# A change to a kernel

A Trainium2 kernel in raw Bass. Each change is traced through the code before it is run; then its result is given, and at the end why.

## The inputs

From the reference program:

~~~python
D_MODEL = 1024
BATCH = 1
SEQ = 2048
DEPTH = 2
DEC_BATCH = 8
DEC_SEQ = 16
PAST_LEN = 256
CHUNK = 64
N_A_LAYERS = DEPTH // 2
N_B_LAYERS = DEPTH - N_A_LAYERS
CONV_WIDTH = 3
D_CONV = D_MODEL
N_HEADS = 16
HEAD_DIM = 64
D_ATTN = N_HEADS * HEAD_DIM
Q_BLOCK = 128
EPS = 1e-6
kernel_name = "yoco_shortconv_stickbreaking_step"
_drawn_inputs = setup_inputs
def setup_inputs(seed: int = 0) -> dict:
    key = jax.random.key(seed)
    ks = jax.random.split(key, 20)
    f32 = jnp.float32
    nrm = lambda k, shape, s: jax.random.normal(k, shape, f32) * s
    return {
        "x_prompt": nrm(ks[0], (BATCH, SEQ, D_MODEL), 1.0),
        "x_sample": nrm(ks[1], (DEC_BATCH, DEC_SEQ, D_MODEL), 1.0),
        "state_conv": nrm(ks[2], (N_A_LAYERS, DEC_BATCH, CONV_WIDTH - 1, D_CONV), 1.0),
        "cache_k": nrm(ks[3], (DEC_BATCH, PAST_LEN, N_HEADS, HEAD_DIM), 1.0),
        "cache_v": nrm(ks[4], (DEC_BATCH, PAST_LEN, N_HEADS, HEAD_DIM), 1.0),
        "a_norm_pre": 1.0 + nrm(ks[5], (N_A_LAYERS, D_MODEL), 0.02),
        "a_w_in": nrm(ks[6], (N_A_LAYERS, D_MODEL, 4 * D_CONV), D_MODEL ** -0.5),
        "a_conv_w": nrm(ks[7], (N_A_LAYERS, CONV_WIDTH, D_CONV), CONV_WIDTH ** -0.5),
        "a_w_out": nrm(ks[8], (N_A_LAYERS, D_CONV, D_MODEL), D_CONV ** -0.5),
        "a_norm_post": 1.0 + nrm(ks[9], (N_A_LAYERS, D_MODEL), 0.02),
        "kv_norm": 1.0 + nrm(ks[10], (D_MODEL,), 0.02),
        "w_k": nrm(ks[11], (D_MODEL, D_ATTN), D_MODEL ** -0.5),
        "w_v": nrm(ks[12], (D_MODEL, D_ATTN), D_MODEL ** -0.5),
        "b_norm_pre": 1.0 + nrm(ks[13], (N_B_LAYERS, D_MODEL), 0.02),
        "b_w_in": nrm(ks[14], (N_B_LAYERS, D_MODEL, 2 * D_ATTN), D_MODEL ** -0.5),
        "b_w_out": nrm(ks[15], (N_B_LAYERS, D_ATTN, D_MODEL), D_ATTN ** -0.5),
        "b_norm_post": 1.0 + nrm(ks[16], (N_B_LAYERS, D_MODEL), 0.02),
    }
def setup_inputs(seed=0):
    import zlib
    import numpy as np
    out = dict(_drawn_inputs(seed))
    spreads = {}
    factors = {'a_norm_post': 3.278, 'kv_norm': 2.886, 'b_norm_pre': 4.149, 'b_norm_post': 4.945}
    for name, (base, spread) in spreads.items():
        noise = np.random.default_rng([zlib.crc32(name.encode()), seed]).standard_normal(out[name].shape)
        drawn = base * np.exp(spread * noise) if base else spread * noise
        out[name] = __import__('jax').numpy.asarray(drawn.astype(out[name].dtype))
    for name, factor in factors.items():
        out[name] = (out[name] * factor).astype(out[name].dtype)
    return out
~~~

## The kernel

This version passes the check below. Parts that the changes do not touch are left out, as marked.

~~~python
import concourse.bass as bass
from concourse import mybir
from contextlib import ExitStack
import itertools
import numpy as np
F32 = mybir.dt.float32
F32R = mybir.dt.float32r
ALU = mybir.AluOpType
ACT = mybir.ActivationFunctionType
P = 128
D = 1024
KT = D // P
SEQ = 2048
NB, NQ = 8, 16
T = SEQ + NB * NQ
NT = T // P
PAST = 256
H, HD = 16, 64
SCALE = HD ** -0.5
EPS = 1e-6
CW = 3
GROUPS = [(0, 512), (512, 512), (1024, 384), (1408, 384), (1792, 384)]
NG = len(GROUPS)
QT = SEQ // P
QG = 4
NGQ = QT // QG
MASKED = -1e30
def nothing(*_):
    pass
def token_tiles(eng, first, second, third=nothing, slots=2):
    def step(j, k):
        at = lambda k: (j + k // slots, k % slots)
# ... lines 33 to 50 left out
def apart(eng, passed):
    eng.sem_inc(passed, 1)
# ... lines 53 to 55 left out
def make_tools(nc, ctx):
    def sb(name, shape, dt=F32):
        return ctx.enter_context(nc.sbuf_tensor(name, shape, dt))
    def pb(name, shape):
        return ctx.enter_context(nc.psum_tensor(name, shape, F32))
    sems = []
    def sem(name):
        sems.append(nc.alloc_semaphore(name))
        return sems[-1]
    def give_back():
        nc.clear_and_free_semaphores(sems)
        nc.all_engine_barrier()
    ctx.callback(give_back)
# ... lines 69 to 75 stand in the diff
        x_in = sb("n_x", [P, S, D])
        xs = sb("n_xs", [P, S, D])
        junk = sb("n_junk", [P, D])
        ss = sb("n_ss", [P, S])
# ... lines 80 to 85 left out
        eps_set, ident_loaded, consts_loaded = sem("n_eps_set"), sem("n_ident_loaded"), sem("n_consts_loaded")
        raw_loaded, gain_loaded, next_loaded = sem2("n_raw_loaded"), sem("n_gain_loaded"), sem("n_next_loaded")
        hi_ready, scaled, split = sem("n_w_hi"), sem("n_w_scaled"), sem("n_w_split")
        projected, passed, warm = sem("n_projected"), sem("n_passed"), sem("n_warm")
        HK = KT // 2
        raw, _, _, (gain, _) = room
        block = ctx.enter_context(nc.Block())
        @block.sync
        def _(sp):
            def load(j, s):
                sp.wait_ge(xs_ready[s], j)
                if is_sample(j, s, S):
                    src = x_sample
                else:
                    src = x_prompt[bass.ds((S * j + s) * P, P), :]
                sp.dma_start(x_in[:, s, :], src).then_inc(x_loaded[s], 16)
            for t in range(S):
                load(0, t)
                if t == 0:
                    sp.dma_start(ident[:, :], ident_in).then_inc(ident_loaded, 16)
            for m in range(2):
                sp.dma_start(raw[:, m, :, :], order[m][0](0)).then_inc(raw_loaded[m], 16)
# ... lines 108 to 111 left out
            for dst, src in consts:
                sp.dma_start(dst, src, allow_slow_non_contiguous=True).then_inc(consts_loaded, 16)
            sp.wait_ge(consts_loaded, 16 * len(consts))
        @block.gpsimd
        def _(pool):
            load_gains(pool, [gain], [gain_in], gain_loaded)
            pool.wait_ge(gain_loaded, 16)
            for s in range(2):
# ... lines 120 to 123 left out
                pool.dma_start(raw[:, s, :, :], order[2 + s][0](0)).then_inc(next_loaded, 16)
            pool.wait_ge(next_loaded, 32)
        @block.scalar
        def _(act):
            act.wait_ge(eps_set, 1)
            act.activation(std[:, 0:1], epsb[:, :], ACT.Sqrt).then_inc(warm, 1)
            act.wait_ge(warm, 1)
            def sums(j, s):
# ... lines 132 to 136 left out
                act.activation(std[:, s:s + 1], ss[:, s:s + 1], ACT.Sqrt, scale=1.0 / D,
                               bias=epsb[:, :]).then_inc(std_ready[s], 1)
            def high(j, s):
                t = S * j + s
                for h in range(2):
                    act.wait_ge(turned[h], t + 1 + S * h)
                    act.activation(xh[:, h * HK:(h + 1) * HK, bass.ds(t * P, P)], ps[:, h, :, :],
                                   ACT.Copy).then_inc(hi_done[h], 1)
            token_tiles(act, sums, high, slots=S)
        @block.vector
        def _(dve):
            dve.memset(epsb[:, :], EPS).then_inc(eps_set, 1)
            def scale(j, s):
# ... lines 150 to 153 left out
                dve.tensor_scalar(xs[:, s, :], x_in[:, s, :], rstd[:, s:s + 1], None,
                                  ALU.mult).then_inc(xs_ready[s], 1)
            def low(j, s):
                t = S * j + s
                at = bass.ds(t * P, P)
                for h in range(2):
                    half = slice(h * HK, (h + 1) * HK)
                    dve.wait_ge(hi_done[h], t + 1)
# ... lines 162 to 170 stand in the diff
            pe.wait_ge(ident_loaded, 16)
            def project_group(g, kt0, kt1):
                a, n = GROUPS[g]
                if kt0 == 0:
# ... lines 175 to 177 left out
                mm = project(pe, pg[g][:, 0:n], room[1][0], room[2][0], xh, xl, a, n, kt0, kt1)
                if kt1 == KT:
                    mm.then_inc(projected, 1)
            for t in range(NT):
                j, s = divmod(t, S)
                pe.wait_ge(xs_ready[s], j + 1)
                for h in range(2):
                    wait_past(pe, lo_done[h], t)
                    for i in range(HK):
                        kt = h * HK + i
                        mm = pe.transpose(ps[:, h, i, :], xs[:, s, kt * P:(kt + 1) * P], ident[:, :])
                    mm.then_inc(turned[h], 1)
# ... lines 190 to 195 left out
def stream_room(nc, ctx, tag, n_gains):
    new = lambda name, shape, dt=F32: ctx.enter_context(nc.sbuf_tensor(tag + name, shape, dt))
# ... lines 198 to 205 left out
    for tile, src in zip(gains, sources):
# ... lines 207 to 255 left out
def project(pe, out, w_h, w_l, x_h, x_l, a, n, kt0=0, kt1=KT):
    for kt in range(kt0, kt1):
# ... lines 258 to 260 left out
        mm = pe.matmul(out, w_l[:, kt, :], x_h[:, kt, r], start=False, stop=(kt == KT - 1))
    return mm
def phase_conv(nc, order, room, pg, st_rows, cw_all, ident, xh, xl, y_t, y_stored, e_stored, conv_p, conv_s):
    with ExitStack() as ctx:
        sb, pb, sem, sem2 = make_tools(nc, ctx)
# ... lines 266 to 278 left out
        passed = sem("c_passed")
# ... lines 280 to 301 left out
        def _(pe):
            for c in range(KT):
                mm = pe.transpose(pm[:, 0, c * 16:(c + 1) * 16], st_rows[:, c * P:(c + 1) * P],
# ... lines 305 to 307 left out
            def projections(c, first_m):
                for m in range(first_m, 4):
                    s = m % 2
                    pe.wait_ge(w_ready[s], 2 * c + m // 2 + 1)
                    for g, (a, n) in enumerate(GROUPS):
                        pe.wait_ge(evac[(m - 1) % 4], NG * c + g + 1)
                        mm = project(pe, pg[g][:, 0:n], wh[s], wl[s], xh, xl, a, n)
# ... lines 315 to 319 left out
            for c in range(KT):
                mm = pe.transpose(pm[0:18, c // 4, (c % 4) * P:(c % 4 + 1) * P], edge[:, c, :], ident[:, :])
# ... lines 322 to 389 left out
def out_weights(nc, ctx, tag):
    wh = ctx.enter_context(nc.sbuf_tensor(tag + "wh", [P, KT, D], F32R))
    at = (nc.sbuf_base + 31) // 32 * 32
# ... lines 393 to 399 left out
X_PARTS = [(0, 2 * i, 2 * i + 2) for i in range(FIRST_PARTS)] + [(1, 0, KT // 2), (1, KT // 2, KT)]
X_PARTS += [(g, 0, KT) for g in range(2, NG)]
def split_high(act, x32, xh, x_hi, first, end):
    for g, k0, k1 in X_PARTS[first:end]:
        a, n = GROUPS[g]
        act.activation(xh[:, k0:k1, a:a + n], x32[:, k0:k1, a:a + n], ACT.Copy).then_inc(x_hi, 1)
def split_low(dve, x32, xh, xl, x_hi, x_lo, first, end):
    for i in range(first, end):
        g, k0, k1 = X_PARTS[i]
# ... lines 409 to 412 left out
def phase_out(nc, tag, y_t, y_stored, e_stored, w_out, post_gain, x_prompt, x_sample, ident, epsb, out_prompt, out_sample,
              x32, xh, xl, x_hi, x_lo, stored, begin_next):
    with ExitStack() as ctx:
        sb, pb, sem, sem2 = make_tools(nc, ctx)
# ... lines 417 to 431 left out
        consts, passed = sem(tag + "consts"), sem(tag + "passed")
# ... lines 433 to 440 left out
        def _(sp):
            def load_y(j, s):
                sp.dma_start(y_in[:, s, :, :], y_view[:, :, bass.ds((2 * j + s) * P, P)]).then_inc(y_loaded[s], 16)
            def load(j, s):
# ... lines 445 to 448 left out
                src = x_sample if is_sample(j, s) else x_prompt[bass.ds((2 * j + s) * P, P), :]
# ... lines 450 to 461 left out
        def _(pool):
            def store(j, s):
                pool.wait_ge(summed[s], j + 1)
                apart(pool, passed)
                dst = out_sample if is_sample(j, s) else out_prompt[bass.ds((2 * j + s) * P, P), :]
# ... lines 467 to 471 left out
        def _(act):
# ... lines 473 to 493 left out
            def keep(j, s):
# ... lines 495 to 579 left out
VW = 512
NVH = D // VW
# ... lines 582 to 585 left out
        sb, pb, sem, sem2 = make_tools(nc, ctx)
        sb("v_x_room", [P, KT * T])
        room = whole_room(sb, "v_", room)
        raw, wh, wl, (gain_kv, gain_b) = room
        hi = sb("v_hi", [P, 2, 512], F32R)
        lo = sb("v_lo", [P, 512], F32R)
# ... lines 592 to 594 left out
        vh = at_top("v_vh", [P, KT, VW], F32R, 0)
        vl, v_raw = (at_top("v_" + n, [P, KT, VW], dt, KT * VW * 4) for n, dt in (("vl", F32R), ("v_raw", F32)))
        pg = [pb(f"v_pg{g}", [P, 512]) for g in range(NG)]
# ... lines 598 to 600 left out
        passed, passed_sp = sem("v_passed"), sem("v_passed_sp")
# ... lines 602 to 605 left out
        v_loaded, v_hi, v_ready = sem2("v_v_loaded", KT), sem("v_v_hi"), sem("v_v_ready")
# ... lines 607 to 609 left out
        NV = NVH * NT
# ... lines 611 to 839 left out
Z_W = 512
ORDER = list(reversed(range(NGQ)))
UNITS = [(g, kp) for g in ORDER for kp in reversed(range(g + 1))]
# ... lines 843 to 846 left out
LEAD = 3800
PE_AT, ACT_AT, DVE_AT, POOL_AT, SP_AT = 0, 0, 600, 900, 1000
ZS, TS, US, KS, PS, AS, LAG = 2, 3, 4, 4, 8, 4, 2
# ... lines 850 to 854 left out
TOP_SIZE, EARLY_SIZE = 16 * SEQ, 8 * SEQ + 4 * (SEQ - FIRST_Q)
# ... lines 856 to 873 left out
PIECE_AT = run_up(piece_width(n) for n in range(N_PIECE))
# ... lines 875 to 903 left out
    for at, gx, m, part in chunks(pr):
# ... lines 905 to 916 left out
        self.top = top
        self.q, self.kh, self.kl = (at_top("a_" + n, [P, SEQ], F32R, at)
                                    for n, at in (("q0", Q_AT), ("kh0", KH_AT), ("kl0", KL_AT)))
# ... lines 920 to 924 left out
        for dst, top, bottom in self.sources:
# ... lines 926 to 937 left out
        _, top, bottom = self.sources[0]
        for part, src in ((slice(0, HD), top), (slice(HD, P), bottom)):
            sp.dma_start(self.q[part, 0:FIRST_Q].bitcast(F32), src[0:HD, 0:FIRST_Q]).then_inc(loaded, 16)
def phase_attend(nc, x_d, qz_v, w_room, qh_t, ql_t, kh_t, kl_t, sz_t, v_prompt, ident, oa_t, ob_t,
                 late, at_top, early, o_stored, ahead):
    with ExitStack() as ctx:
        sb, pb, sem, sem2 = make_tools(nc, ctx)
# ... lines 945 to 952 left out
        v_in = sb("a_v_in", [P, 2, QT, HD])
        a = sb("a_a", [P, US, QG, Z_W])
        keep = sb("a_keep", [P, KS, Z_W + 1])
        prod = sb("a_prod", [P, PS, Z_W + 2])
        ath = sb("a_ath", [P, AS, QG * P], F32R)
        atl = sb("a_atl", [P, AS, QG * P], F32R)
# ... lines 959 to 965 left out
        restart = pb("a_restart", [P, Z_W])
        assert nc.sbuf_base <= early.top - (TOP_SIZE - EARLY_SIZE)
        passed, passed_sp, q_rest = sem("a_passed"), sem("a_passed_sp"), sem("a_q_rest")
        qk_loaded, v_loaded = sem2("a_qk_loaded"), sem2("a_v_loaded")
        v_hi, v_ready = sem2("a_v_hi"), sem2("a_v_ready")
        z_ready, z_used, scanned, weighted = (sem("a_" + n) for n in ("z_ready", "z_used", "scanned", "weighted"))
        t_ready, at_hi, at_split, av_done = (sem("a_" + n) for n in ("t_ready", "at_hi", "at_split", "av_done"))
        ends_set, restart_set, o_read = sem("a_ends_set"), sem("a_restart_set"), sem("a_o_read")
# ... lines 974 to 1015 left out
        def _(sp):
# ... lines 1017 to 1021 left out
            def load_v(pr, hh):
                cols = bass.ds((2 * pr + hh) * HD, HD)
# ... lines 1024 to 1034 left out
            def do(what, pr, hh, n):
                last = is_pair(pr, NPAIR - 1)
                if what == "out":
# ... lines 1038 to 1040 left out
                    rows, at = bass.ds((2 * pr + hh) * HD, HD), slice(g * QG * P, (g + 1) * QG * P)
# ... lines 1042 to 1112 left out
        def _(pe):
# ... lines 1114 to 1131 left out
            def multiply(pr, hh, b):
                u, j = BLOCKS[b]
                c0, kb = block_from(b), QG * UNITS[u][1] + j
# ... lines 1135 to 1143 left out
            def value(pr, hh, b):
# ... lines 1145 to 1152 left out
                for q in range(block_from(b) // P, QG):
                    mm = pe.transpose(pt[:, turn_slot(hh, b), q * P:(q + 1) * P],
# ... lines 1155 to 1159 left out
            def chunk(pr, gx, m, part):
# ... lines 1161 to 1170 left out
                for k in range(PART_KT):
# ... lines 1172 to 1175 left out
                    mm = pe.matmul(pq[:, 0:n], wl[m][:, kt, :], x_h, start=False, stop=(kt == KT - 1))
# ... lines 1177 to 1191 left out
        def _(act):
            act.sem_inc(z_used, ZS)
            def score(pr, hh, n):
# ... lines 1195 to 1201 left out
                act.activation(keep[:, n % KS, 0:w], pz[:, n % ZS, 0:w], ACT.Sigmoid,
                               scale=-SCALE).then_inc(z_used, 1)
# ... lines 1204 to 1286 left out
        def _(pool):
# ... lines 1288 to 1296 left out
            def split_v(pr, hh):
                pool.wait_ge(v_loaded[hh], 16 * (pr + 1))
                apart(pool, passed)
                pool.tensor_copy(v2[hh][:, :, 0, :], v_in[:, hh, :, :]).then_inc(v_hi[hh], 1)
                pool.wait_ge(v_hi[hh], pr + 1)
                pool.tensor_tensor(v2[hh][:, :, 1, :], v_in[:, hh, :, :], v2[hh][:, :, 0, :].bitcast(F32),
                                   ALU.subtract).then_inc(v_ready[hh], 1)
# ... lines 1304 to 1335 left out
class Ahead:
# ... lines 1337 to 1350 left out
    def load_keys(self, sp, b):
        for kb in range(PAST // P):
            sp.dma_start(self.k_in[:, kb, :], self.cache_k[b, kb * P:(kb + 1) * P, :]).then_inc(self.k_loaded, 16)
    def load_sample(self, sp):
        self.load_keys(sp, 0)
        for dst, src in zip(self.new, self.new_from):
            sp.dma_start(dst[:, :, :], feature_major(src)[:, :, SEQ:T]).then_inc(self.new_loaded, 16)
    def load_y(self, sp, u, s):
        tok = bass.ds((QT - 1 - u) * P, P)
        for i, v in enumerate(self.y_from):
            sp.dma_start(self.y_in[:, s, i, :, :], feature_major(v)[:, :, tok]).then_inc(self.y_loaded[s], 16)
    def load_x(self, sp, u, s):
        sp.dma_start(self.x_io[:, s, :], self.x1[bass.ds((QT - 1 - u) * P, P), :]).then_inc(self.x_loaded[s], 16)
    def load_heads(self, sp, u, kts):
        tok = slice((QT - 1 - u) * P, (QT - u) * P)
        for i, v in enumerate(self.y_from[:2]):
            sp.dma_start(self.y_in[:, u, i, kts, :], feature_major(v)[:, kts, tok]).then_inc(self.y_loaded[u], 16)
    def load_tile(self, sp, u):
        tok = slice((QT - 1 - u) * P, (QT - u) * P)
        self.load_heads(sp, u, slice(0, KT - 1))
        sp.dma_start(self.y_in[:, u, 2, :, :], feature_major(self.y_from[2])[:, :, tok]).then_inc(self.y_loaded[u], 16)
# ... lines 1372 to 1378 stand in the diff
        NK, KB = PAST + NQ, PAST // P
        HP = KT // 2
# ... lines 1381 to 1386 stand in the diff
        y_loaded, x_loaded = ahead.y_loaded, ahead.x_loaded
        wh = sb("g_wh", [P, KT, D], F32R)
        gain = sb("g_gain", [P, D])
        yh, yl = ([at_weights(f"g_{n}{s}", [P, KT, P], F32R, (2 * i + s) * KT * P * 4) for s in range(2)]
                  for i, n in enumerate(("yh", "yl")))
# ... lines 1392 to 1406 stand in the diff
        w_hi, w_lo = sem("g_w_hi"), sem("g_w_lo")
        gain_loaded, passed, passed_sp = sem("g_gain_loaded"), sem("g_passed"), sem("g_passed_sp")
        y_sum, y_whole, y_hi, y_lo = sem2("g_y_sum"), sem2("g_y_whole"), sem2("g_y_hi"), sem2("g_y_lo")
        stored = sem2("g_stored")
        mm_done, squared, std_ready, rstd_ready = (sem("g_mm_done"), sem("g_squared"), sem("g_std_ready"),
                                                   sem("g_rstd_ready"))
        normed, summed = sem("g_normed"), sem("g_summed")
# ... lines 1414 to 1420 stand in the diff
        assert NB == KT and QT == 2 * NB
        def rounds(first, end):
            for r in range(first, end):
# ... lines 1424 to 1429 left out
            step(NB - 1)
        def is_step(j, *which):
            return isinstance(j, int) and j in which
# ... lines 1433 to 1441 stand in the diff
                    apart(sp, passed_sp)
                    ahead.load_y(sp, 2 * j + 3, 1)
                if not is_step(j, 0):
                    sp.wait_ge(stored[1], 16 * j)
# ... lines 1446 to 1453 stand in the diff
                if not is_step(j, NB - 1):
                    ahead.load_x(sp, 2 * j + 2, 0)
                else:
                    sp.dma_start(x_io[:, 0, :], ahead.x1[SEQ:T, :]).then_inc(x_loaded[0], 16)
                if not is_step(j, NB - 2, NB - 1):
                    sp.wait_ge(k_turned, NROUND * j + 2 * NROUND)
                    apart(sp, passed_sp)
                    ahead.load_keys(sp, j + 2)
                if not is_step(j, NB - 1):
                    sp.wait_ge(y_lo[0], j + 2)
                    apart(sp, passed_sp)
                    if is_step(j, NB - 2):
                        sp.dma_start(y_in[:, 0, 2, :, :], feature_major(ahead.y_from[2])[:, :, SEQ:T])\
                          .then_inc(y_loaded[0], 16)
                    else:
                        ahead.load_y(sp, 2 * j + 4, 0)
            load_v(0)
            sp.dma_start(gain[:, :], post_gain.partition_broadcast(P)).then_inc(gain_loaded, 16)
            sp.wait_ge(k_turned, NROUND)
            ahead.load_keys(sp, 1)
            for s in range(2):
                sp.wait_ge(o_stored[s], 32 * H * NGQ // 2)
            sp.wait_ge(y_lo[0], 1)
            ahead.load_y(sp, 2, 0)
            steps(sp, step)
        @block.gpsimd
        def _(pool):
            def pads(b):
                at_b = bass.ds(b * NQ, NQ)
                for top in range(2):
                    rows = slice(top * HD, (top + 1) * HD)
                    for pad, q in ((pad_h, qh), (pad_l, ql)):
                        pool.tensor_copy(pad[rows, :, :].rearrange("p f (i r) -> p f i r", r=PAD)
                                         [:, :, :, top * NQ:(top + 1) * NQ],
                                         q[rows, :, at_b].rearrange("p (f i) t -> p f i t", f=2)).then_inc(small, 1)
                    pool.wait_ge(small, 6 * b + 2 * (top + 1))
# ... lines 1490 to 1495 stand in the diff
                dst = out_sample if is_step(j, NB) else out_prompt[bass.ds((QT - 1 - s - 2 * j) * P, P), :]
                pool.dma_start(dst, x_io[:, s, :]).then_inc(stored[s], 16)
            def step(j):
                if not is_step(j, 0):
                    store(j - 1, 1)
                if not is_step(j, NB - 1):
                    pool.wait_ge(z_ready, 2 * j + 2)
                    apart(pool, passed)
# ... lines 1504 to 1516 stand in the diff
            pool.wait_ge(stored[0], 16 * (NB + 1))
            pool.wait_ge(stored[1], 16 * NB)
        @block.tensor
        def _(pe):
# ... lines 1521 to 1526 left out
            def half(j, s, n):
# ... lines 1528 to 1530 left out
                for kt in range(KT):
                    mm = products(s, n, kt)
                if n == 1:
                    mm.then_inc(mm_done, 1)
            def turn_keys(b, first, end):
# ... lines 1536 to 1542 stand in the diff
                    for i in range(4):
                        cols = slice((i0 + i) * P, (i0 + i + 1) * P)
                        mm = pe.transpose(pka[:, slot, i, :], k_in[:, kb, cols], ident[:, :])
                    mm.then_inc(k_turned, 1)
            def score(b):
                pe.wait_ge(small, 6 * (b + 1))
                pe.wait_ge(k_lo, NROUND * (b + 1))
                for f in range(2):
                    if not is_step(b, 0):
                        pe.wait_ge(picked, 2 * HP * (b - 1) + HP * (f + 1))
                    for i in range(HP):
                        hi, lo = (pad[:, f, i * P:(i + 1) * P] for pad in (pad_h, pad_l))
                        kh, kl = (kt[:, HP * f + i, :] for kt in (kth, ktl))
# ... lines 1556 to 1563 stand in the diff
                else:
# ... lines 1565 to 1581 stand in the diff
                    pe.wait_ge(picked, 2 * HP * b + HP * (f + 1))
                    pe.transpose(pka[:, f, 0, :], own[:, f, :], ident[:, :]).then_inc(o_turned, 1)
            def step(j):
                if is_step(j, 0):
                    for kt in range(KT):
                        pe.wait_ge(w_lo, kt + 1)
                        for s, n in ((0, 0), (0, 1), (1, 0)):
                            pe.wait_ge(y_lo[s], 1)
                            mm = products(s, n, kt)
                            if kt == KT - 1 and (s, n) == (0, 1):
                                mm.then_inc(mm_done, 1)
# ... lines 1593 to 1612 left out
                if not is_step(j, 0):
# ... lines 1614 to 1620 left out
        def _(act):
            def high_keys(b, first, end):
                for r, slot, kb, i0 in rounds(first, end):
                    act.wait_ge(k_turned, NROUND * b + r + 1)
                    act.activation(kth[:, i0:i0 + 4, kb * P:(kb + 1) * P], pka[:, slot, :, :],
                                   ACT.Copy).then_inc(k_hi, 1)
# ... lines 1627 to 1639 stand in the diff
                    for top in range(2):
                        rows = slice(top * HD, (top + 1) * HD)
                        mine = pka[rows, f, 0, :].rearrange("p (i g q) -> p i g q", g=2, q=NQ)[:, :, top, :]
                        act.activation(o_t[rows, HP * f:HP * (f + 1), bass.ds(b * NQ, NQ)], mine,
                                       ACT.Copy).then_inc(o_read, 1)
            def high(j, s):
                act.wait_ge(y_whole[s], j + 1)
                if not is_step(j, 0):
                    act.wait_ge(mm_done, 2 * j + s - 1)
                act.activation(yh[s][:, :, :], y_in[:, s, 0, :, :], ACT.Copy).then_inc(y_hi[s], 1)
            def rms(j, s):
                u = 2 * j + s
                act.wait_ge(mm_done, u + 1)
                if not is_step(j, 0) or s == 1:
# ... lines 1654 to 1656 left out
                act.activation(std[:, s:s + 1], ss[:, s:s + 1], ACT.Sqrt, scale=1.0 / D,
                               bias=epsb[:, :]).then_inc(std_ready, 1)
            def high_weights(first, end):
                for kt in range(first, end):
                    act.wait_ge(w_loaded[kt], 16)
                    act.activation(wh[:, kt, :], raw[:, kt, :], ACT.Copy).then_inc(w_hi, 1)
# ... lines 1663 to 1687 left out
        def _(dve):
            def low_keys(b, first, end):
                for r, slot, kb, i0 in rounds(first, end):
                    cols = slice(kb * P, (kb + 1) * P)
                    dve.wait_ge(k_hi, NROUND * b + r + 1)
                    dve.tensor_tensor(ktl[:, i0:i0 + 4, cols], pka[:, slot, :, :],
                                      kth[:, i0:i0 + 4, cols].bitcast(F32), ALU.subtract).then_inc(k_lo, 1)
# ... lines 1695 to 1704 stand in the diff
                    for i in range(HP):
                        rows = slice(2 * NQ * i, 2 * NQ * (i + 1))
                        dve.tensor_copy(own[rows, f, :], pzo[rows, f, i * P:(i + 1) * P]).then_inc(picked, 1)
            def whole(j, s):
                y = y_in[:, s, 0, :, :]
                dve.wait_ge(y_loaded[s], 48 * (j + 1) + 32)
                dve.tensor_tensor(y, y, y_in[:, s, 1, :, :], ALU.add).then_inc(y_sum[s], 1)
                dve.wait_ge(y_sum[s], j + 1)
                dve.tensor_tensor(y, y, y_in[:, s, 2, :, :], ALU.mult).then_inc(y_whole[s], 1)
            def whole_sample():
                dve.wait_ge(y_loaded[0], 48 * NB + 32 + 16)
                dve.wait_ge(o_read, 4 * NB)
                dve.tensor_tensor(y_in[:, 0, 0, :, :], o_t[:, :, :], y_in[:, 0, 2, :, :], ALU.mult)                   .then_inc(y_whole[0], 1)
            def low(j, s):
                dve.wait_ge(y_hi[s], j + 1)
                dve.tensor_tensor(yl[s][:, :, :], y_in[:, s, 0, :, :], yh[s][:, :, :].bitcast(F32),
                                  ALU.subtract).then_inc(y_lo[s], 1)
            def tail(j, s):
# ... lines 1723 to 1726 left out
                dve.scalar_tensor_tensor(xn[:, :], ph[:, s, :], rstd[:, s:s + 1], gain[:, :],
                                         ALU.mult, ALU.mult).then_inc(normed, 1)
                dve.wait_ge(normed, u + 1)
                dve.wait_ge(x_loaded[s], 16 * (j + 1))
                dve.tensor_tensor(x_io[:, s, :], xn[:, :], x_io[:, s, :], ALU.add).then_inc(summed, 1)
            def low_weights(first, end):
                for kt in range(first, end):
                    dve.wait_ge(w_hi, kt + 1)
                    dve.tensor_tensor(wl[:, kt, :], raw[:, kt, :],
                                      wh[:, kt, :].bitcast(F32), ALU.subtract).then_inc(w_lo, 1)
            def step(j):
# ... lines 1738 to 1743 stand in the diff
                if not is_step(j, NB - 1):
                    low_keys(j + 1, 2, NROUND)
                pick(j)
                if not is_step(j, NB - 1):
# ... lines 1748 to 1751 left out
            whole(0, 0)
            low_keys(0, 0, NROUND)
            whole(0, 1)
            low(0, 0)
# ... lines 1756 to 1761 stand in the diff
            steps(dve, step)
            whole_sample()
            low(NB, 0)
            tail(NB - 1, 1)
# ... lines 1766 to 1772 stand in the diff
    kp, vp, ks, vs = heads(k_prompt), heads(v_prompt), heads(k_sample), heads(v_sample)
    def scratch(name, shape):
        return nc.dram_tensor(name, shape, F32, kind="Internal").ap()
    y_t, qh_t, ql_t, kh_t, kl_t, sz_t, oa_t, ob_t = (
        scratch(n, [D, T]) for n in ("y_t", "qh_t", "ql_t", "kh_t", "kl_t", "sz_t", "oa_t", "ob_t"))
    x1 = scratch("x1", [T, D])
    x_d = scratch("x_d", [NGX, P, KT, 2, PW])
    with ExitStack() as ctx:
# ... lines 1781 to 1789 stand in the diff
        at_weights = lambda name, shape, dt, at: nc.alloc_sbuf_tensor_at(name, shape, dt, offset=w_at + at)
        at_top = lambda name, shape, dt, at: nc.alloc_sbuf_tensor_at(name, shape, dt,
                                                                     offset=top - (TOP_SIZE - EARLY_SIZE) + at)
        y_stored, e_stored = sem2("c_y_stored", NG), sem("c_e_stored")
        early = Early(sem, sem2, at_top, top, qh_t, ql_t, kh_t, kl_t)
        with ExitStack() as act_ctx:
            slab_at = (nc.sbuf_base + 31) // 32 * 32
            act_ctx.enter_context(nc.sbuf_tensor("slab", [P, KT * T], F32))
            at_slab = lambda name, dt: nc.alloc_sbuf_tensor_at(name, [P, KT, T], dt, offset=slab_at)
            with ExitStack() as conv_ctx:
                new = lambda name, shape, dt=F32: conv_ctx.enter_context(nc.sbuf_tensor(name, shape, dt))
                xh, st_rows, cw_all = new("a_xh", [P, KT, T], F32R), new("st_rows", [NB * 2, D]), new("cw_all", [P, KT, CW])
                xl = at_slab("a_xl", F32R)
                room = whole_room(new, "c_", w_room)
                order = conv_order(a_w_in[0], room)
# ... lines 1805 to 1812 stand in the diff
                           conv_s[0].rearrange("b w d -> (b w) d"))
            x32, xl = at_slab("b_x32", F32), at_slab("b_xl", F32R)
            xh = nc.alloc_sbuf_tensor_at("b_xh", [P, KT, T], F32R, offset=(nc.sbuf_base + 31) // 32 * 32)
            x_hi, x_lo, x1_stored = sem("b_x_hi"), sem("b_x_lo"), sem2("x1_stored")
# ... lines 1817 to 1820 left out
            phase_out(nc, "f_", y_t, y_stored, e_stored, a_w_out[0], a_norm_post[0], xp, xsm, ident, epsb, x1[0:SEQ, :],
                      x1[SEQ:T, :], x32, xh, xl, x_hi, x_lo, x1_stored, begin_next=lambda pool, sem: begin_stream(
                          pool, w_room, first, [kv_norm, b_norm_pre[0]], sem, "f_next_",
                          sem("f_next_split")))
            phase_keys(nc, k_v, w_v, qz_v, w_room, ident, x32, xh, xl, x_hi, x_lo, x1_stored, x_d, qh_t, ql_t, kh_t,
                       kl_t, kp, vp, ks, vs, early, at_top)
        late_at = (nc.sbuf_base + 31) // 32 * 32
        ctx.enter_context(nc.sbuf_tensor("late", [P, LATE_SIZE // 4], F32))
        late = lambda name, shape, dt, at: nc.alloc_sbuf_tensor_at(name, shape, dt, offset=late_at + at)
        o_stored = sem2("a_o_stored")
        ahead = Ahead(sem, sem2, late, at_top, qh_t, ql_t, kh_t, kl_t, cache_k.rearrange("b t h d -> b t (h d)"), oa_t,
# ... lines 1832 to 1838 stand in the diff
_OUTS = [(1, SEQ, D), (NB, NQ, D), (1, 1, 2, D), (1, NB, 2, D), (1, SEQ, H, HD), (1, SEQ, H, HD),
         (NB, NQ, H, HD), (NB, NQ, H, HD)]
def kernel(**inputs):
    import concourse.bacc as bacc
    from concourse.bass_utils import run_bass_kernel_spmd
# ... lines 1844 to 1850 stand in the diff
    build(nc, *args)
    r = run_bass_kernel_spmd(nc, [{"in_" + n: a for n, a in arrays.items()}], core_ids=[0])
    return tuple(r.results[0][f"out_{i}"] for i in range(len(_OUTS)))
~~~

## The check

Each version is built for the chip and then run in the instruction-level simulator with its race detector on. The run must end, and the outputs must be finite and agree with the reference within bounds. A version can fail by a data race, a semaphore race, a deadlock, NaN or inf, wrong values, a read of memory that it has not written, or a refusal by the build. The simulator fills memory that was never written with NaN and refuses most reads of bytes that still belong to an earlier tile.

## Change 1, to the kernel above

~~~diff
--- before.py
+++ after.py
@@ -69,7 +69,7 @@
     def sem2(name, n=2):
         return [sem(f"{name}{i}") for i in range(n)]
     return sb, pb, sem, sem2
-def phase_norm_in(nc, x_prompt, x_sample, ident, ident_in, epsb, xh, xl, consts, rounded, order, gain_in, room, pg):
+def phase_norm_in(nc, x_prompt, x_sample, ident, ident_in, epsb, xh, xl, consts, order, gain_in, room, pg):
     with ExitStack() as ctx:
         sb, pb, sem, sem2 = make_tools(nc, ctx)
         S = 4
@@ -162,9 +162,6 @@
                     dve.tensor_tensor(xl[:, half, at], ps[:, h, :, :], xh[:, half, at].bitcast(F32),
                                       ALU.subtract).then_inc(lo_done[h], 1)
             token_tiles(dve, scale, low, slots=S)
-            dve.wait_ge(consts_loaded, 16 * len(consts))
-            for dst, src in rounded:
-                dve.tensor_copy(dst[:, :], src[:, :])
         @block.tensor
         def _(pe):
             pe.sem_inc(turned[1], S)
@@ -1372,7 +1369,7 @@
         self.load_x(sp, u, u)
 def feature_major(ap):
     return ap.rearrange("(kt p) t -> p kt t", p=P)
-def phase_finish(nc, ahead, at_weights, top, cache_v, v_sample, ident, epsb, identr, mask_r, o_stored, post_gain,
+def phase_finish(nc, ahead, at_weights, top, cache_v, v_sample, ident, epsb, first_s, o_stored, post_gain,
                  out_prompt, out_sample):
     with ExitStack() as ctx:
         sb, pb, sem, sem2 = make_tools(nc, ctx)
@@ -1381,6 +1378,7 @@
         W = HP * P
         PAD = P + 2 * NQ
         NROUND = KB * KT // 4
+        KEYS_AT = [kb * P for kb in range(KB)] + [NK - P]
         raw, wl, k_in, y_in, x_io = ahead.raw, ahead.wl, ahead.k_in, ahead.y_in, ahead.x_io
         qh, ql, knh, knl = ahead.new
         w_loaded, k_loaded, new_loaded = ahead.w_loaded, ahead.k_loaded, ahead.new_loaded
@@ -1392,15 +1390,23 @@
         xn = sb("g_xn", [P, D])
         ss, std, rstd = (sb("g_" + n, [P, 2]) for n in ("ss", "std", "rstd"))
         pad_h, pad_l = (sb(f"s_{n}", [P, 2, HP * PAD], F32R) for n in ("pad_h", "pad_l"))
-        v_in = sb("s_v_in", [P, KB, D])
-        vn_in = sb("s_vn_in", [NQ, D])
+        NV = KB + 1
+        v_at = (nc.sbuf_base + 31) // 32 * 32
+        sb("s_v_room", [P, NV * D])
+        v_in, vl = (nc.alloc_sbuf_tensor_at("s_" + n, [P, NV, D], dt, offset=v_at)
+                    for n, dt in (("v_in", F32), ("vl", F32R)))
+        vh = sb("s_vh", [P, NV, D], F32R)
         kth, ktl = (sb(f"s_{n}", [P, KT, NK], F32R) for n in ("kth", "ktl"))
         a = sb("s_a", [P, 2, NK])
-        keep = sb("s_keep", [P, 2, NK])
-        prod = sb("s_prod", [P, 2, NK + 1])
-        at = [sb(f"s_at{f}", [P, KB + 1, P]) for f in range(2)]
+        at_at = (nc.sbuf_base + 31) // 32 * 32
+        sb("s_at_room", [P, 4 * NV * P])
+        shared = lambda name, shape, dt, at: nc.alloc_sbuf_tensor_at(name, shape, dt, offset=at_at + at)
+        keep, prod = (shared("s_" + n, [P, 2, NK], F32, i * 2 * NK * 4) for i, n in enumerate(("keep", "prod")))
+        ath, atl = ([shared(f"s_{n}{f}", [P, NV, P], F32R, (2 * i + f) * NV * P * 4) for f in range(2)]
+                    for i, n in enumerate(("ath", "atl")))
+        restart = sb("s_restart", [P, NK])
         own = sb("s_own", [P, 2, P])
-        o_t = sb("s_o_t", [P, KT, P])
+        o_t = qh
         ph = pb("g_ph", [P, 2, D])
         pzo = pb("s_pzo", [P, 2, W])
         pka = pb("s_pka", [P, 2, 4, P])
@@ -1414,7 +1420,8 @@
         v_loaded, cleared, small = sem("s_v_loaded"), sem("s_cleared"), sem("s_small")
         k_turned, k_hi, k_lo = sem("s_k_turned"), sem("s_k_hi"), sem("s_k_lo")
         z_ready, z_used, scanned, weighted = sem("s_z_ready"), sem("s_z_used"), sem("s_scanned"), sem("s_weighted")
-        a_turned, at_ready, av_done = sem("s_a_turned"), sem("s_at_ready"), sem("s_av_done")
+        v_open, v_hi, v_ready, restart_set = sem("s_v_open"), sem("s_v_hi"), sem("s_v_ready"), sem("s_restart_set")
+        a_turned, at_hi, at_ready, av_done = sem("s_a_turned"), sem("s_at_hi"), sem("s_at_ready"), sem("s_av_done")
         picked, o_turned, o_read = sem("s_picked"), sem("s_o_turned"), sem("s_o_read")
         assert nc.sbuf_base <= top - (TOP_SIZE - EARLY_SIZE)
         block = ctx.enter_context(nc.Block())
@@ -1433,9 +1440,11 @@
         @block.sync
         def _(sp):
             def load_v(b):
+                sp.wait_ge(v_open, b + 1)
+                apart(sp, passed_sp)
                 for kb in range(KB):
                     sp.dma_start(v_in[:, kb, :], cache_v[b, kb * P:(kb + 1) * P, :]).then_inc(v_loaded, 16)
-                sp.dma_start(vn_in[:, :], v_sample[bass.ds(b * NQ, NQ), :]).then_inc(v_loaded, 16)
+                sp.dma_start(v_in[P - NQ:P, KB, :], v_sample[bass.ds(b * NQ, NQ), :]).then_inc(v_loaded, 16)
             def step(j):
                 if not is_step(j, NB - 1):
                     sp.wait_ge(y_lo[1], j + 1)
@@ -1446,8 +1455,6 @@
                     apart(sp, passed_sp)
                     ahead.load_x(sp, 2 * j + 1, 1)
                 if not is_step(j, NB - 1):
-                    sp.wait_ge(av_done, 2 * j + 2)
-                    apart(sp, passed_sp)
                     load_v(j + 1)
                 sp.wait_ge(stored[0], 16 * j + 16)
                 apart(sp, passed_sp)
@@ -1490,6 +1497,13 @@
                     apart(pool, passed)
                 for dst, src in ((kth, knh), (ktl, knl)):
                     pool.tensor_copy(dst[:, :, PAST:NK], src[:, :, at_b]).then_inc(small, 1)
+            def split_v(b):
+                pool.wait_ge(v_loaded, 16 * NV * (b + 1))
+                apart(pool, passed)
+                pool.tensor_copy(vh[:, :, :], v_in[:, :, :]).then_inc(v_hi, 1)
+                pool.wait_ge(v_hi, b + 1)
+                pool.tensor_tensor(vl[:, :, :], v_in[:, :, :], vh[:, :, :].bitcast(F32),
+                                   ALU.subtract).then_inc(v_ready, 1)
             def store(j, s):
                 pool.wait_ge(summed, 2 * j + s + 1)
                 apart(pool, passed)
@@ -1504,13 +1518,26 @@
                     pool.wait_ge(small, 6 * j + 6)
                     apart(pool, passed)
                     pads(j + 1)
+                if not is_step(j, NB - 1):
+                    pool.wait_ge(av_done, 2 * j + 2)
+                    apart(pool, passed)
+                    pool.memset(v_in[:, KB, :], 0.0).then_inc(v_open, 1)
                 store(j, 0)
+                if not is_step(j, NB - 1):
+                    split_v(j + 1)
+            pool.memset(v_in[:, KB, :], 0.0).then_inc(v_open, 1)
             for pad in (pad_h, pad_l):
                 pool.memset(pad[:, :, :].bitcast(F32), 0.0).then_inc(cleared, 1)
-            pool.memset(prod[:, :, NK:NK + 1], 1.0).then_inc(cleared, 1)
+            pool.memset(a[:, :, NK - 1:NK], 0.0).then_inc(cleared, 1)
             pool.wait_ge(cleared, 3)
             pool.wait_ge(new_loaded, 64)
             pads(0)
+            for s in range(2):
+                pool.wait_ge(o_stored[s], 32 * H * NGQ // 2)
+            apart(pool, passed)
+            pool.memset(restart[:, 0:PAST], 0.0).then_inc(restart_set, 1)
+            pool.tensor_copy(restart[:, PAST:NK], first_s[:, :]).then_inc(restart_set, 1)
+            split_v(0)
             steps(pool, step)
             store(NB - 1, 1)
             store(NB, 0)
@@ -1536,7 +1563,7 @@
                 if first == 0:
                     pe.wait_ge(k_loaded, 16 * KB * (b + 1))
                     if not is_step(b, 0):
-                        pe.wait_ge(at_ready, 4 * b)
+                        pe.wait_ge(at_ready, 2 * b)
                 for r, slot, kb, i0 in rounds(first, end):
                     if r >= 2:
                         pe.wait_ge(k_lo, NROUND * b + r - 1)
@@ -1556,8 +1583,8 @@
                         o = pzo[:, f, 0:NK]
                         pe.matmul(o, hi, kh, start=(i == 0), stop=False)
                         pe.matmul(o, hi, kl, start=False, stop=False)
-                        pe.matmul(o, lo, kh, start=False, stop=False)
-                    pe.matmul(pzo[:, f, PAST:NK], identr[:, :], mask_r[:, :], start=False, stop=True)                        .then_inc(z_ready, 1)
+                        mm = pe.matmul(o, lo, kh, start=False, stop=(i == HP - 1))
+                    mm.then_inc(z_ready, 1)
             def turn_weights(b):
                 if not is_step(b, 0):
                     pe.wait_ge(o_read, 4 * b)
@@ -1565,17 +1592,20 @@
                     pe.wait_ge(k_lo, NROUND)
                 for f in range(2):
                     pe.wait_ge(weighted, 2 * b + f + 1)
-                    for kb in range(KB):
-                        pe.transpose(pka[:, f, kb, :], a[:, f, kb * P:(kb + 1) * P], ident[:, :])
-                    pe.transpose(pka[0:NQ, f, KB, :], a[:, f, PAST:NK], ident[:, :]).then_inc(a_turned, 1)
+                    for kb, k0 in enumerate(KEYS_AT):
+                        mm = pe.transpose(pka[:, f, kb, :], a[:, f, k0:k0 + P], ident[:, :])
+                    mm.then_inc(a_turned, 1)
             def weigh(b):
-                pe.wait_ge(v_loaded, 16 * (KB + 1) * (b + 1))
+                pe.wait_ge(v_ready, b + 1)
                 for f in range(2):
-                    pe.wait_ge(at_ready, 4 * b + 2 * (f + 1))
+                    pe.wait_ge(at_ready, 2 * b + f + 1)
                     cols = slice(f * W, (f + 1) * W)
-                    for kb in range(KB):
-                        pe.matmul(pzo[:, f, :], at[f][:, kb, :], v_in[:, kb, cols], start=(kb == 0), stop=False)
-                    pe.matmul(pzo[:, f, :], at[f][0:NQ, KB, :], vn_in[:, cols], start=False, stop=True)                        .then_inc(av_done, 1)
+                    o = pzo[:, f, :]
+                    for kb in range(NV):
+                        pe.matmul(o, ath[f][:, kb, :], vh[:, kb, cols], start=(kb == 0), stop=False)
+                        pe.matmul(o, ath[f][:, kb, :], vl[:, kb, cols], start=False, stop=False)
+                        mm = pe.matmul(o, atl[f][:, kb, :], vh[:, kb, cols], start=False, stop=(kb == NV - 1))
+                    mm.then_inc(av_done, 1)
             def turn_out(b):
                 pe.wait_ge(k_lo, NROUND * ((b + 2) if not is_step(b, NB - 1) else NB))
                 for f in range(2):
@@ -1627,13 +1657,12 @@
             def squash(b):
                 for f in range(2):
                     act.wait_ge(z_ready, 2 * b + f + 1)
-                    act.activation(a[:, f, :], pzo[:, f, 0:NK], ACT.Sigmoid, scale=SCALE)
+                    act.activation(a[:, f, 0:NK - 1], pzo[:, f, 0:NK - 1], ACT.Sigmoid, scale=SCALE)
                     act.activation(keep[:, f, :], pzo[:, f, 0:NK], ACT.Sigmoid, scale=-SCALE).then_inc(z_used, 1)
             def weights(b):
                 for f in range(2):
                     act.wait_ge(a_turned, 2 * b + f + 1)
-                    act.activation(at[f][:, 0:KB, :], pka[:, f, 0:KB, :], ACT.Copy).then_inc(at_ready, 1)
-                    act.activation(at[f][0:NQ, KB, :], pka[0:NQ, f, KB, :], ACT.Copy).then_inc(at_ready, 1)
+                    act.activation(ath[f][:, :, :], pka[:, f, 0:NV, :], ACT.Copy).then_inc(at_hi, 1)
             def out(b):
                 for f in range(2):
                     act.wait_ge(o_turned, 2 * b + f + 1)
@@ -1695,10 +1724,16 @@
             def scan(b):
                 for f in range(2):
                     dve.wait_ge(z_used, 2 * b + f + 1)
-                    dve.tensor_tensor_scan(prod[:, f, 0:NK][:, ::-1], keep[:, f, :][:, ::-1],
-                                           keep[:, f, :][:, ::-1], 1.0, ALU.mult, ALU.bypass).then_inc(scanned, 1)
+                    dve.tensor_tensor_scan(prod[:, f, :][:, ::-1], keep[:, f, :][:, ::-1],
+                                           restart[:, ::-1], 0.0, ALU.mult, ALU.add).then_inc(scanned, 1)
                     dve.wait_ge(scanned, 2 * b + f + 1)
-                    dve.tensor_tensor(a[:, f, :], a[:, f, :], prod[:, f, 1:NK + 1], ALU.mult).then_inc(weighted, 1)
+                    dve.tensor_tensor(a[:, f, 0:NK - 1], a[:, f, 0:NK - 1], prod[:, f, 1:NK],
+                                      ALU.mult).then_inc(weighted, 1)
+            def low_weighted(b):
+                for f in range(2):
+                    dve.wait_ge(at_hi, 2 * b + f + 1)
+                    dve.tensor_tensor(atl[f][:, :, :], pka[:, f, 0:NV, :], ath[f][:, :, :].bitcast(F32),
+                                      ALU.subtract).then_inc(at_ready, 1)
             def pick(b):
                 for f in range(2):
                     dve.wait_ge(av_done, 2 * b + f + 1)
@@ -1738,6 +1773,7 @@
                 if not is_step(j, 0):
                     tail(j - 1, 1)
                     low(j, 1)
+                low_weighted(j)
                 if not is_step(j, NB - 1):
                     low_keys(j + 1, 0, 2)
                 tail(j, 0)
@@ -1756,6 +1792,7 @@
             low(0, 1)
             low_weights(0, KT // 2)
             dve.wait_ge(cleared, 3)
+            dve.wait_ge(restart_set, 2)
             scan(0)
             low_weights(KT // 2, KT)
             dve.wait_ge(gain_loaded, 16)
@@ -1766,7 +1803,7 @@
             tail(NB, 0)
 def build(nc, x_prompt, x_sample, state_conv, cache_k, cache_v, a_norm_pre, a_w_in, a_conv_w, a_w_out,
           a_norm_post, kv_norm, w_k, w_v, b_norm_pre, b_w_in, b_w_out, b_norm_post, ident_in,
-          mask_s_in, y_prompt, y_sample, conv_p, conv_s, k_prompt, v_prompt, k_sample, v_sample):
+          first_s_in, y_prompt, y_sample, conv_p, conv_s, k_prompt, v_prompt, k_sample, v_sample):
     flat = lambda ap: ap.rearrange("b t d -> (b t) d")
     heads = lambda ap: ap.rearrange("b t h d -> (b t) (h d)")
     xp, xsm, yp, ysm = flat(x_prompt), flat(x_sample), flat(y_prompt), flat(y_sample)
@@ -1781,9 +1818,7 @@
         sb, pb, sem, sem2 = make_tools(nc, ctx)
         ident = sb("ident", [P, P])
         epsb = sb("eps", [P, 1])
-        mask_s = sb("mask_s", [P, NQ])
-        identr = sb("identr", [P, P], F32R)
-        mask_sr = sb("mask_sr", [P, NQ], F32R)
+        first_s = sb("first_s", [P, NQ])
         w_at = (nc.sbuf_base + 31) // 32 * 32
         w_room = stream_room(nc, ctx, "w_", 2)
         top = (nc.sbuf_top - EARLY_SIZE) // 32 * 32
@@ -1805,8 +1840,8 @@
                 consts = [(st_rows[:, :], state_conv[0].rearrange("b w d -> (b w) d"))]
                 consts += [(cw_all[:, :, w], a_conv_w[0, w].rearrange("(c p) -> p c", p=P)) for w in range(CW)]
                 pg = [conv_ctx.enter_context(nc.psum_tensor(f"c_pg{g}", [P, 512], F32)) for g in range(NG)]
-                consts += [(mask_s[:, :], mask_s_in)]
-                phase_norm_in(nc, xp, xsm, ident, ident_in, epsb, xh, xl, consts, [(identr, ident), (mask_sr, mask_s)],
+                consts += [(first_s[:, :], first_s_in)]
+                phase_norm_in(nc, xp, xsm, ident, ident_in, epsb, xh, xl, consts,
                               order, a_norm_pre[0], room, pg)
                 phase_conv(nc, order, room, pg, st_rows, cw_all, ident, xh, xl, y_t, y_stored, e_stored,
                            conv_p[0, 0],
@@ -1832,7 +1867,7 @@
                       ob_t, sz_t, b_w_out[0], x1)
         phase_attend(nc, x_d, qz_v, w_room, qh_t, ql_t, kh_t, kl_t, sz_t, vp, ident, oa_t, ob_t,
                      late, at_top, early, o_stored, ahead)
-        phase_finish(nc, ahead, at_weights, top, cache_v.rearrange("b t h d -> b t (h d)"), vs, ident, epsb, identr, mask_sr,
+        phase_finish(nc, ahead, at_weights, top, cache_v.rearrange("b t h d -> b t (h d)"), vs, ident, epsb, first_s,
                      o_stored, b_norm_post[0], yp, ysm)
 _INS = ["x_prompt", "x_sample", "state_conv", "cache_k", "cache_v", "a_norm_pre", "a_w_in", "a_conv_w",
         "a_w_out", "a_norm_post", "kv_norm", "w_k", "w_v", "b_norm_pre", "b_w_in", "b_w_out", "b_norm_post"]
@@ -1844,7 +1879,7 @@
     nc = bacc.Bacc("TRN2", target_bir_lowering=False, num_devices=1)
     arrays = {name: np.ascontiguousarray(inputs[name]) for name in _INS}
     arrays["ident"] = np.eye(P, dtype=np.float32)
-    arrays["mask_s"] = np.where(np.arange(NQ)[None, :] >= np.arange(P)[:, None] % NQ, MASKED, 0.0)\
+    arrays["first_s"] = np.where(np.arange(NQ)[None, :] == np.arange(P)[:, None] % NQ, 1.0, 0.0)\
         .astype(np.float32)
     args = [nc.dram_tensor("in_" + n, a.shape, F32, kind="ExternalInput").ap() for n, a in arrays.items()]
     args += [nc.dram_tensor(f"out_{i}", s, F32, kind="ExternalOutput").ap() for i, s in enumerate(_OUTS)]
~~~

### Trace

1. The diff, in order.
- `phase_norm_in` loses `rounded`, and the DVE loses a wait on `consts_loaded` and two copies.
- `phase_finish` takes `first_s` in place of `identr, mask_r`. `KEYS_AT` is added.
- SBUF: `v_in` and `vl` share one room, and `vh` is new. `keep, prod` share a room with `ath, atl`. `restart` is new, and `o_t = qh`.
- Semaphores `v_open, v_hi, v_ready, restart_set, at_hi` are new. `at_ready` now counts 2 per sample.
- SP: `load_v` waits on `v_open`. Pool: a memset, `split_v`, `restart` and a wait on `o_stored`.
- PE: the mask matmul goes, three full transposes feed `pka`, and `weigh` has three products per block.
- ACT: `a` loses its last column, and `ath` is one copy. DVE: a restarting scan and `low_weighted`.
- `build` and `kernel`: `first_s` replaces `mask_s`.

2. Constants. `consts` swaps one entry for another, so its length is unchanged. SP keeps `sp.wait_ge(consts_loaded, 16 * len(consts))`, so `first_s` is loaded before phase 1 ends. `identr` and `mask_sr` have no printed reader left. Closed.

3. Scan arithmetic. NK = 272. The reversed recurrence is `prod[k] = keep[k]*prod[k+1] + restart[k]`, starting at 0.0. For query q = 5, columns 271 down to 262 give 0, column 261 gives 0+1 = 1, and column 260 gives `keep[260]`. The weight at k is `a[k]*prod[k+1]`: nonzero only for k ≤ 260, with factor 1 at 260. For q = 15, `restart[271]` = 1 and `prod[271]` = 1. Column 271 of `a` is the memset zero, and neither `squash` nor the multiply touches it. Row p holds query p % 16, as in the old mask. Values are right.

4. Who writes `restart` and column 271? Pool increments `cleared` twice for the pads and once for `a`, making 3. `restart_set` gets 2. DVE waits for both before `scan(0)`. PE reads `a` only after `weighted`. Closed.

5. Third key block. `KEYS_AT` = [0, 128, 144]. Block 2 covers keys 144..271, so keys 144..255 appear twice in `ath`. `v_in[:, 2, :]` is zeroed, then rows 112..127 receive the 16 new keys. The repeated keys meet zero rows and count once. Closed.

6. V pipeline. `load_v(0)` waits for `v_open` 1, from the first Pool memset. It makes 3 DMAs, so `v_loaded` = 48 = 16*NV. `split_v(0)` copies to `vh`, waits `v_hi` 1, then subtracts in place into `vl` at the same addresses, and `v_ready` = 1. In step 3, Pool waits `av_done` 8, which covers `weigh(3)`, then memsets (`v_open` 5). SP's `load_v(4)` waits 5, and `split_v(4)` waits 16*3*5 = 240. The last load is b = 7 in step 6. `vh` is rewritten only after that same `av_done`. Closed.

7. Could Pool and SP now block each other? In step j Pool issues the memset before `store(j, 0)`. SP takes `load_v(j + 1)` before `sp.wait_ge(stored[0], 16 * j + 16)`. SP's earlier `stored[1]` at 16*j comes from `store(j - 1, 1)`, the first item of Pool's step. There is no cycle between these two. The ACT step and most of the PE step are left out, so a cycle through `low_weighted` cannot be fully excluded, and nothing printed forms one.

8. `o_t = qh`. Does `out(b)` overwrite queries still needed? It writes columns 16b..16b+15. `pads(b)` read those before its `small` increments, `score(b)` waits `small` at 6*(b+1), and `out(b)` follows `score(b)`. `pads(b + 1)` reads other columns. `whole_sample` waits `o_read` at 4*NB. Closed.

9. PSUM `pka`. Slot f is 4*128*4 = 2048 bytes, one bank. ACT copies slot f and raises `at_hi`, then DVE subtracts from slot f, so they never share a bank. `turn_keys(b)` waits `at_ready` 2*b, which `low_weighted(b-1)` reaches. All three blocks are written on 128 partitions. Closed.

10. Aliased room, by byte. `[2, 272]` fp32 is 2176 bytes. `keep[0]` is 0..1087, `keep[1]` 1088..2175, `prod[0]` 2176..3263, `prod[1]` 3264..4351. One `ath` is 3*128*4 = 1536: `ath[0]` 0..1535, `ath[1]` 1536..3071, `atl[0]` 3072..4607, `atl[1]` 4608..6143. The room is 4*3*128*4 = 6144 bytes, so it fits. The halves do not line up: `ath[0]` covers 448 bytes of `keep[1]`.

11. Next sample over the old one. `squash(b+1)` f=0 writes `keep[0]` after `z_ready`, whose matmul waited for `picked` of half 0, hence `av_done` 2b+1; only `ath[0]` lies there. f=1 needs `picked` of half 1, hence `av_done` 2b+2, covering both `ath`. `scan(b+1)` writes `prod` after z_used, and the score matmul behind it follows `weigh(b)` on PE; the Trainium skill page on TensorE says MATMULs complete in program order. Closed.

12. Within one sample: is `keep[1]` dead when ACT writes `ath[0]`? DVE does scan 0, multiply 0 (`weighted` 2b+1), then waits z_used 2b+2 and runs scan 1, which reads `keep[:, 1, :]`. PE's `pe.wait_ge(weighted, 2 * b + f + 1)` with f=0 passes after multiply 0. It transposes and raises `a_turned` to 2b+1. ACT's `act.wait_ge(a_turned, 2 * b + f + 1)` with f=0 then lets `act.activation(ath[f][:, :, :], ...)` write 0..1535. Nothing in this chain mentions scan 1. The engines have their own streams, and the Trainium skill's overview says they synchronize only through semaphores.

13. Does another wait close it? `turn_weights` also waits `o_read` 4*b, which concerns the previous sample, or `k_lo` NROUND, raised before `scan(0)`. For b=0, PE's step-0 loop waits `w_lo` up to 8, and DVE raises 5..8 after `scan(0)`; if `turn_weights(0)` stands after that loop, sample 0 is safe. For b≥1 a wait on `y_lo[1]` at b+1 before `turn_weights(b)` would close it if `scan(b)` ends the preceding DVE step. The PE lines 1593 to 1612 and DVE lines 1748 to 1751 are left out, so no such wait is shown.

14. The other overlaps inside a sample. `ath[1]` covers `keep[1]` and `prod[0]`, but waits `a_turned` 2b+2, after multiply 1. `atl[0]` covers `prod[1]`, but DVE writes it after its own multiply 1, with a DVE wait on `normed` in `tail(b - 1, 1)` in between for b≥1; for b=0 its wait on `at_hi` likely covers it. Only the 448 bytes of step 10 stay open.

15. Memory of the preceding phase. Pool waits `o_stored` before `restart` and `split_v(0)`. The `a` memset and the key copies come earlier, at addresses moved up by `vh`'s 12288 bytes. The place of the output staging in `phase_attend` is left out, so no finding. The space total cannot be formed either: `late` and the weight room are left out, and the growth is roughly 8 KiB.

16. Weighing. Arithmetic, counts, V pipeline and `o_t` hold. The one fault the printed lines leave standing is ACT writing `ath[0]` over bytes 1088..1535 while DVE may still read `keep[1]` in scan 1. It depends on unseen PE order, so it is likely rather than certain. The forecast is a data race there; should an earlier `y_lo[1]` wait order it, the version would pass.

Verdict before the run: it fails with a data race (chance of passing: 44 in 100).

### Result

The version failed with a data race.

~~~text
RaceCondition: Single-core race (core 0)
WRITE(s_ath0_27170) without proper synchronization with prior op READ(s_keep_27168) which is DVE instruction #1920, but this WRITE is only synchronized with DVE instructions through #1919.
Prior Instruction I-28742 : DVE TensorScalarPtr wait:S[s_z_used]>=4 out=[dt.float32@s_prod_27169_set+543:[[544, 128], [-1, 272]]] in=[dt.float32@s_keep_27168_set+543:[[544, 128], [-1, 272]], 0, dt.float32@s_restart_set+271:[[272, 128], [-1, 272]]] op0=AluOpType.mult reverse0=False op1=AluOpType.add reverse1=False apply_transpose=False is_tensor_scalar_addr=False is_scalar_tensor_tensor=True is_tensor_tensor_scan=True negate_second_output=False  update:S[s_scanned]++1
Current Instruction I-28494 : ACT Activation wait:S[s_a_turned]>=R[Activation_tmp_28491] out=[dt.float32r@s_ath0_27170_set:[[384, 128], [1, 384]]] in=[dt.float32@s_pka_set:[[1024, 128], [1, 384]], 0, 1, 0] func=ActivationFunctionType.Copy  update:S[s_at_hi]++1
~~~

## Trying a fix

Step 12 found this. The message's DVE #1920 is scan 1 of sample 1, waiting `s_z_used` at 4 and reading `keep[1]`; the ACT write is `ath[0]`, covered only through #1919. The write needs an order after that scan, whose multiply raises `weighted` to 2b+2.

~~~diff
--- before.py
+++ after.py
@@ -1661,4 +1661,5 @@
                     act.activation(keep[:, f, :], pzo[:, f, 0:NK], ACT.Sigmoid, scale=-SCALE).then_inc(z_used, 1)
             def weights(b):
+                act.wait_ge(weighted, 2 * b + 2)
                 for f in range(2):
                     act.wait_ge(a_turned, 2 * b + f + 1)
~~~

With `weighted` at 2b+2, scan 1 and both multiplies are over before `ath[0]` is written, and `atl[0]` is then also ordered behind them. `squash(b)` raises both `z_used` counts before `weights(b)` needs them, so no cycle is likely. All `weighted` increments come from DVE in order. No bytes are added. What remains is a fault in later samples, or wrong values from keeping `o_t` in the tile `qh`; passing is the likelier result. Chance of passing: 83 in 100.

The patched version passed the check.

The pass confirms that the added wait cures the reported race; the patched version was not run on a chip. The wait asks slightly more than the fault needs: `scanned` at 2b+2 would cover the read, while `weighted` also holds ACT until multiply 1 is done. The values held too, so the forecast's doubt over `o_t = qh` did not come true.

## Why change 1 failed

Where two buffers share bytes, a write to one needs an order after the last read of every half of the other that it overlaps. The rule comes from the byte map of the room and from the message. Before the change, `keep`, `prod` and `at` were separate `sb` tensors, so no wait was needed here.

A chip is exposed too: the Trainium skill's overview says the engines run in parallel and synchronize only through semaphores. Overwriting there is possible, not run.

The trace in hindsight. Steps 10 and 12 decided it: the byte map, and the chain that bypasses scan 1.

Step 13 left open whether an unseen wait closes the gap, because the PE and DVE step lines are left out. The message settles that none does for sample 1, and says nothing of sample 0.

Steps 7 and 15 also rested on left-out lines. The patched version keeps those lines and passes the check, so the build and the simulator found no deadlock, space shortage or staging conflict there.

To carry over. When a change puts buffers into one room, list the byte ranges per half and check each write against the last reader of every half it overlaps, not only the half with the same index.
